# A change to a kernel

A Trainium2 kernel in raw Bass. Each change is traced through the code before it is run; then its result is given, and at the end why.

## The inputs

From the reference program:

~~~python
D_MODEL = 1024
BATCH = 1
SEQ = 256
DEPTH = 2
GRID_W = 64
CTX_LEN = 256
N_HEADS = 8
N_KV_HEADS = 2
HEAD_DIM = 64
GROUP = N_HEADS // N_KV_HEADS
WINDOW = 128
BLOCK = 128
ROPE_BASE = 10000.0
ROPE_FREQS = HEAD_DIM // 4
CONF_W = 256
CONF_K = 31
SC_W = 256
SC_K = 3
FN_W = 256
FN_GROUPS = 4
FN_GROUP_W = FN_W // FN_GROUPS
N_BRANCH = 4
Q_W = N_HEADS * HEAD_DIM
KV_W = N_KV_HEADS * HEAD_DIM
IN_SIZES = (Q_W, KV_W, KV_W, 2 * CONF_W, SC_W, SC_W, SC_W, FN_W, N_BRANCH * D_MODEL)
IN_W = Q_W + 2 * KV_W + 2 * CONF_W + 3 * SC_W + FN_W + N_BRANCH * D_MODEL
D_FF = 2816
FFN_K = 3
EPS = 1e-6
NEG_INF = -1e30
kernel_name = "hybrid_parallel_mixer_dit_block"
_drawn_inputs = setup_inputs
def setup_inputs(seed: int = 0) -> dict:
    key = jax.random.key(seed)
    ks = jax.random.split(key, 25)
    D = D_MODEL
    def nrm(k, shape, s):
        return jax.random.normal(k, shape, jnp.float32) * s
    return {
        "x": nrm(ks[0], (BATCH, SEQ, D), 1.0),
        "c": nrm(ks[1], (BATCH, D), 1.0),
        "ctx": nrm(ks[2], (BATCH, CTX_LEN, D), 1.0),
        "c_ctx": nrm(ks[3], (D,), 1.0),
        "w_ada": nrm(ks[4], (DEPTH, D, 6 * D), 0.5 * D ** -0.5),
        "b_ada": nrm(ks[5], (DEPTH, 6 * D), 0.02),
        "g_mix": 1.0 + nrm(ks[6], (DEPTH, D), 0.02),
        "w_in": nrm(ks[7], (DEPTH, D, IN_W), D ** -0.5),
        "attn_sink": nrm(ks[8], (DEPTH, N_HEADS), 1.0),
        "conf_dw_w": nrm(ks[9], (DEPTH, CONF_K, CONF_W), CONF_K ** -0.5),
        "conf_dw_b": nrm(ks[10], (DEPTH, CONF_W), 0.02),
        "conf_ln_g": 1.0 + nrm(ks[11], (DEPTH, CONF_W), 0.02),
        "conf_ln_b": nrm(ks[12], (DEPTH, CONF_W), 0.02),
        "sc_w": nrm(ks[13], (DEPTH, SC_K, SC_W), SC_K ** -0.5),
        "w_br_attn": nrm(ks[14], (DEPTH, Q_W, D), Q_W ** -0.5),
        "w_br_conf": nrm(ks[15], (DEPTH, CONF_W, D), CONF_W ** -0.5),
        "w_br_sconv": nrm(ks[16], (DEPTH, SC_W, D), SC_W ** -0.5),
        "w_br_fourier": nrm(ks[17], (DEPTH, FN_W, D), FN_W ** -0.5),
        "w_out": nrm(ks[18], (DEPTH, D, D), D ** -0.5),
        "g_ffn": 1.0 + nrm(ks[19], (DEPTH, D), 0.02),
        "w_up": nrm(ks[20], (DEPTH, D, 2 * D_FF), D ** -0.5),
        "ffn_dw_w": nrm(ks[21], (DEPTH, FFN_K, D_FF), FFN_K ** -0.5),
        "ffn_dw_b": nrm(ks[22], (DEPTH, D_FF), 0.02),
        "w_down": nrm(ks[23], (DEPTH, D_FF, D), D_FF ** -0.5),
        "g_final": 1.0 + nrm(ks[24], (D,), 0.02),
    }
def setup_inputs(seed=0):
    import zlib
    import numpy as np
    out = dict(_drawn_inputs(seed))
    spreads = {}
    factors = {'ctx': 3.307,
     'g_mix': 4.827,
     'attn_sink': 8.0,
     'conf_dw_b': 64.0,
     'conf_ln_g': 200.0,
     'conf_ln_b': 200.0,
     'g_ffn': 20.199,
     'ffn_dw_b': 29.533,
     'g_final': 23.077}
    for name, (base, spread) in spreads.items():
        noise = np.random.default_rng([zlib.crc32(name.encode()), seed]).standard_normal(out[name].shape)
        drawn = base * np.exp(spread * noise) if base else spread * noise
        out[name] = __import__('jax').numpy.asarray(drawn.astype(out[name].dtype))
    for name, factor in factors.items():
        out[name] = (out[name] * factor).astype(out[name].dtype)
    return out
~~~

## The kernel

This version passes the check below. Parts that the changes do not touch are left out, as marked.

~~~python
from contextlib import ExitStack
import concourse.bass as bass
from concourse import mybir
F32 = mybir.dt.float32
F32R = mybir.dt.float32r
BF16 = mybir.dt.bfloat16
ALU = mybir.AluOpType
ACT = mybir.ActivationFunctionType
AX = mybir.AxisListType
P = 128
D = 1024
DEPTH = 2
SEQ = 256
CTX = 256
KD = D // P
N_HEADS = 8
HEAD = 64
Q_W, KV_W = 512, 128
CONF_W, CONF_K = 256, 31
SC_W, SC_K = 256, 3
FN_W = 256
D_FF = 2816
HALF_FF = D_FF // 2 // P
EPS = 1e-6
NT = SEQ + CTX
PAD = (CONF_K - 1) // 2
SLOTS = 4
# ... lines 28 to 31 left out
ADA_L = ADA_A + ADA_B
PHASES = [("in", 18, 8), ("fn", 8, 10), ("sc", 8, 10), ("at", 12, 8), ("cf", 8, 10), ("out", 8, 8),
          ("up0", 22, 8), ("dn0", 8, HALF_FF), ("up1", 22, 8), ("dn1", 8, HALF_FF)]
START, SIZE, LEN = {}, [], {}
for _name, _count, _tiles in PHASES:
    START[_name] = len(SIZE)
    LEN[_name] = _count
    SIZE += [_tiles] * _count
PER_LAYER = len(SIZE)
# ... lines 41 to 59 left out
PLACE = {_f: _p for _p, _f in enumerate(FILLS)}
def ada_vectors(a):
    return 2 if a < ADA_L or a % ADA_L < 16 else 1
ADA_STEPS, _s = {}, 0
for _kind, _a in FILLS:
    if _kind == "ada":
# ... lines 66 to 71 stand in the diff
                  ("ln_g", DEPTH * 2), ("ln_b", DEPTH * 2), ("sc_w", DEPTH * 2 * SC_K),
                  ("ffn_w", DEPTH * 2 * HALF_FF * 3), ("ffn_b", DEPTH * 2 * HALF_FF), ("eps", 1), ("one", 1)]:
    VEC[_name] = _at
    _at += _n
NVEC = _at
MAT, _at = {}, 0
for _name, _n in [("ident", 128), ("mean", 128), ("fold", 32), ("rot", 128), ("chan", 256), ("pos", 1024),
                  ("cos", 256), ("sin", 256)]:
    MAT[_name] = _at
# ... lines 81 to 84 left out
class Step:
    def __init__(self, n, idx, i=None):
        self.n, self.idx, self.i = n, idx, i
        self.slot = n % SLOTS
    def up(self, base, per=4):
        return base if self.i is None else base + per * self.i
# ... lines 91 to 94 left out
def walk(eng, layer, name, step, lead=0, skip=0, keep=0):
    first, count = layer * PER_LAYER + START[name], LEN[name]
# ... lines 97 to 101 left out
    for idx in range(lead, min(skip * SLOTS, count)):
        step(Step(first + idx, idx))
    if groups:
# ... lines 105 to 107 left out
        lead = 0
    for idx in range(max(lead, groups * SLOTS), count):
        step(Step(first + idx, idx))
def program(nc, io):
    ctx = ExitStack()
    with ctx:
        base = -(-nc.sbuf_base // 32) * 32
        top = [base]
        def at(name, shape, dt, offset):
            return nc.alloc_sbuf_tensor_at(name, [P] + shape, dt, offset=offset)
        def place(name, shape, dt=F32):
            size = 4
            for s in shape:
                size *= s
            offset = top[0]
            top[0] += -(-size // 32) * 32
            return at(name, shape, dt, offset)
        SLOT = HALF_FF * P
        raw = place("raw", [SLOTS, SLOT])
        w_hi = place("w_hi", [SLOTS, SLOT], F32R)
        w_lo = place("w_lo", [SLOTS, SLOT], F32R)
        sum_off = top[0]
        ada_sum = place("ada_sum", [2, KD * P])
        X = place("X", [KD, NT])
        h_off = top[0]
        h_hi = place("h_hi", [KD, NT], F32R)
        h_lo = place("h_lo", [KD, NT], F32R)
        y_off = top[0]
        y_hi = place("y_hi", [8, NT], F32R)
        y_lo = place("y_lo", [8, NT], F32R)
        yc_hi = place("yc_hi", [2, NT], F32R)
        yc_lo = place("yc_lo", [2, NT], F32R)
        top[0] = max(top[0], y_off + 4 * (16 * NT + 2 * NT + 2 * 2 * (SEQ + 2)))
        q_off = top[0]
        q = place("q", [4, NT])
# ... lines 143 to 154 left out
        csil_wide = at("csil_wide", [KD, 32], F32, t_off + 4 * NT * 2)
        mod = place("mod", [2, ADA_L, 2])
        gsc = place("gsc", [2, 2, KD])
        nsink = place("nsink", [DEPTH * N_HEADS])
        small = place("small", [2, 6, 2])
        band = at("band", [3, P], BF16, top[0])
        top[0] += 2 * 3 * P
        root_col = place("root_col", [NT // P])
        ada_part = place("ada_part", [2, P * KD // 32])
        assert top[0] <= nc.sbuf_usable_end, (top[0], nc.sbuf_usable_end)
        mg_hi = at("mg_hi", [KD, NT], F32R, y_off)
        mg_lo = at("mg_lo", [KD, NT], F32R, y_off + 4 * KD * NT)
# ... lines 167 to 172 stand in the diff
        pc = at("pc", [2, NT], F32, y_off + 4 * 16 * NT)
        cx = at("cx", [2, 2, SEQ + 2], F32, y_off + 4 * 18 * NT)
        tmp = [at(f"tmp{b}", [NT], F32, t_off + 4 * NT * b) for b in range(2)]
        sig = [at(f"sig{b}", [NT], F32, t_off + 4 * NT * (2 + b)) for b in range(2)]
        qsig = [q[:, b, :] for b in range(2)]
        gtmp = [at(f"gtmp{b}", [NT], F32, sum_off + 4 * NT * b) for b in range(2)]
        gsig = [at(f"gsig{b}", [NT], F32, sum_off + 4 * NT * (2 + b)) for b in range(2)]
        assert 4 * NT * 4 <= 4 * 2 * KD * P
        y_out = at("y_out", [KD, SEQ], F32, h_off)
        psA = [ctx.enter_context(nc.psum_tensor(f"psA{b}", [P, 512], F32)) for b in range(4)]
        psB = [ctx.enter_context(nc.psum_tensor(f"psB{b}", [P, 512], F32)) for b in range(4)]
# ... lines 184 to 195 left out
        def sem(name):
            return ctx.enter_context(nc.semaphore(name))
        raw_full = [sem(f"raw_full{s}") for s in range(SLOTS)]
        first_in = [sem(f"first_in{c}") for c in range(KD)]
        first_mm, first_row, first_turn, first_mod, wide_zero = map(sem, (
            "first_mm", "first_row", "first_turn", "first_mod", "wide_zero"))
        first_sq, first_sum = sem("first_sq"), sem("first_sum")
        mats_late = sem("mats_late")
        x_full = [sem(f"x_full{j}") for j in range(4)]
        mats_in, vecs_in, x_again, stored = map(sem, ("mats_in", "vecs_in", "x_again", "stored"))
        band_in, band_done, gated = map(sem, ("band_in", "band_done", "gated"))
        head_done, rest_done = sem("head_done"), sem("rest_done")
        chunk_done = sem("chunk_done")
        evac = sem("evac")
        ada_acc, reduced = sem("ada_acc"), sem("ada_reduced")
        folded, v_mm, v_done, inv_col, spread, sq_last, half_done, x_half = map(sem, (
            "folded", "v_mm", "v_done", "inv_col", "spread", "sq_last", "half_done", "x_half"))
        tap_pool = sem("tap_pool")
        csil_done, nsink_done, mod_done, gsc_done = map(sem, ("csil_done", "nsink_done", "mod_done", "gsc_done"))
        sq_done, sq_sum, stat, root, inv, ht, h_head, h_rest = map(sem, (
            "sq_done", "sq_sum", "stat", "root", "inv", "ht", "h_head", "h_rest"))
        pads, rot, rope, fc_mm, fc, fn_mm, fn_head, fn_rest = map(sem, (
            "pads", "rot", "rope", "fc_mm", "fc", "fn_mm", "fn_head", "fn_rest"))
        sc_step, sc_head, sc_rest, sigd = map(sem, ("sc_step", "sc_head", "sc_rest", "sigd"))
        s_mm, negm, expd, den, pn, t_mm, pt, o_mm, o_head, o_rest = map(sem, (
            "s_mm", "negm", "expd", "den", "pn", "t_mm", "pt", "o_mm", "o_head", "o_rest"))
        tap, ln_mean, ln_xc, ln_sq, ln_var, ln_root, ln_inv, ln_n, ln_silu, ln_head, ln_rest = map(sem, (
# ... lines 223 to 228 stand in the diff
        def V(name, i):
            return vec[:, VEC[name] + i:VEC[name] + i + 1]
        def Vd(name, i):
            return vec[:, bass.ds(VEC[name] + i, 1)]
        def streams(layer):
# ... lines 234 to 240 left out
        def f_in(layer, c):
            return X[:, c, 0:NT] if layer == 0 else X[:, c, SEQ:NT]
        def pb(layer, c):
            return X[:, 6 + c, 0:NT] if layer == 0 else X[:, 6 + c, SEQ:NT]
# ... lines 245 to 250 left out
        NB = [len(batches(0)), len(batches(1))]
        B0 = [0, NB[0]]
        def at_place(layer, place, late):
            count, every = NB[layer], 1 + layer
# ... lines 255 to 267 left out
        def _(sp):
# ... lines 269 to 280 left out
            for j in range(4):
                sp.dma_start(X[:, 2 * j:2 * j + 2, :], io["x"][:, 2 * j:2 * j + 2, :]).then_inc(x_full[j], 16)
# ... lines 283 to 292 left out
            for layer in range(DEPTH):
                for name, _, tiles in PHASES:
                    src = io[f"w_{name}{layer}"]
                    def load(st):
# ... lines 297 to 300 left out
                        dst = raw[:, p % SLOTS, 0:tiles * P]
# ... lines 302 to 321 left out
        def _(pool):
# ... lines 323 to 326 left out
            for layer in range(DEPTH):
                if layer:
                    pool.wait_ge(chunk_done, PER_LAYER)
                    pool.memset(cx[:, :, :, :], 0.0).then_inc(pads, 1)
                    pool.memset(glu[:, :, :, :], 0.0).then_inc(pads, 1)
                S = streams(layer)
# ... lines 333 to 336 left out
                pool.wait_ge(evac, n0 + 14)
# ... lines 338 to 352 left out
                dst = both(acc[:, 1, 0:T], T)
                c0 = POOL_STEPS * layer
                pool.wait_ge(sc_step, s0 + 12)
                pool.wait_ge(evac, n0 + LEN["in"])
                for j in range(CONF_K):
                    w = V("conf_w", TAPS * layer + CONF_K + j)
                    src = glu[:, 1, 0:S, j:j + SEQ]
# ... lines 360 to 364 left out
                    pool.tensor_scalar(part, src, w, 0.0, ALU.mult, ALU.add).then_inc(tap_pool, 1)
                    pool.wait_ge(tap_pool, c0 + 2 * j + 1)
                    pool.tensor_tensor(dst, dst, part, ALU.add).then_inc(tap_pool, 1)
                def add(n, idx, o, src):
                    pool.wait_ge(evac, n + idx + 1)
                    dst = branch_sum(layer, o)
                    pool.tensor_tensor(dst, dst, src[:, 0:T], ALU.add).then_inc(m_sum, 1)
# ... lines 372 to 378 left out
                for f in range(2):
                    p0 = HALF_FF * (2 * layer + f)
                    def hidden_rest(st):
                        if st.idx % 2:
                            pair, b = st.idx // 2, (st.idx // 2) % 2
                            pool.wait_ge(hid_head, st.up(p0 + pair + 1, 2))
                            dst = hid_lo[:, bass.ds(st.up(pair, 2), 1), 0:T].rearrange("p a t -> p (a t)")
                            src = hid_hi[:, bass.ds(st.up(pair, 2), 1), 0:T].rearrange("p a t -> p (a t)")
                            pool.tensor_tensor(dst, sig[b][:, 0:T], src.bitcast(F32), ALU.subtract)\
                                .then_inc(hid_rest, 1)
                    walk(pool, layer, f"up{f}", hidden_rest)
        @block.tensor
        def _(pe):
            def product(out, st, tile, hi, lo, first, last):
                w0 = w_hi[:, st.slot, tile * P:(tile + 1) * P]
                w1 = w_lo[:, st.slot, tile * P:(tile + 1) * P]
# ... lines 395 to 400 stand in the diff
                    pe.wait_ge(evac, st.up(st.n - SLOTS + 1))
            def from_h(st, T, out):
                for kk in range(KD):
                    mm = product(out, st, kk, h_hi[:, kk, 0:T], h_lo[:, kk, 0:T], kk == 0, kk == KD - 1)
                return mm
# ... lines 406 to 422 left out
            def reduce_group(g, bank):
                vs = ada_vectors(8 * g)
                pe.wait_ge(folded, POS[g] + 1)
                for j in range(4):
                    rows = slice(32 * j, 32 * j + 32)
                    out = bank[rows, 0:2 * KD].rearrange("p (v c) -> p v c", v=2)[:, 0:vs, :]
                    part = ada_part[:, 0:vs, :].rearrange("p v (c j) -> p v c j", j=4)[:, :, :, j]
                    mm = pe.matmul(out, M("fold", 32), part, start=True, stop=True)
                mm.then_inc(reduced, 1)
            def reduce_in_front(st):
                if st.i is None and st.n in REDUCE:
                    pe.wait_ge(evac, st.n - SLOTS + 1)
                    reduce_group(REDUCE[st.n], psB[st.n % 2])
# ... lines 436 to 442 stand in the diff
                    begin(st)
                splits = [slice(0, T)] if r is None else [slice(SEQ * s, SEQ * (s + 1)) for s in range(T // SEQ)]
                for s, cols in enumerate(splits):
                    for kk in range(count):
                        if r is not None and s == 0 and kk == 3 and norm_streams(r) > 1:
# ... lines 448 to 455 stand in the diff
                begin(st)
                for s, bank in enumerate((psA[st.slot], psB[1])):
                    cols = slice(SEQ * s, SEQ * (s + 1))
                    for kk in range(count):
                        mm = product(bank[:, cols], st, kk, hi[:, kk, cols], lo[:, kk, cols],
                                     kk == 0, kk == count - 1)
                    mm.then_inc(chunk_done if s else half_done, 1)
            def mean_square(r, s):
                if s:
                    pe.wait_ge(root, normed(r, 0))
                for last, squares in enumerate((sqa, sqb)):
# ... lines 467 to 498 left out
            for at_ in range(KD + max(FIRST_LAG)):
                if at_ + 1 < KD:
                    first_product(at_ + 1)
                if at_ < KD:
                    pe.wait_ge(h_rest, 2 * (at_ + 1))
                for j in range(FIRST_LEAD):
                    kk = at_ - FIRST_LAG[j]
                    if 0 <= kk < KD:
# ... lines 507 to 510 left out
                        if kk == KD - 1:
                            mm.then_inc(chunk_done, 1)
                    if j == 0 and at_ + 1 < KD:
                        turn_first(at_ + 1)
            for layer in range(DEPTH):
# ... lines 516 to 528 left out
                def fourier_positions():
                    pe.wait_ge(fc, fc0 + T // P)
                    for s in range(streams(layer)):
                        for c in range(2):
                            out = psB[2 * s + c][:, 0:SEQ]
                            for h in range(2):
                                mid = f_mid(layer, 2 * s + h)
                                for part in range(2):
                                    mm = pe.matmul(out, mid[:, c, part * P:(part + 1) * P],
                                                   M("pos", SEQ, 512 * h + 256 * part),
# ... lines 539 to 545 stand in the diff
                    if not (layer and idx == 5):
                        begin(st)
                    if layer and idx == 4:
                        pair = [st, Step(n0 + 5, 5)]
                        begin(pair[1])
                        for s in range(2):
                            cols = slice(SEQ * s, SEQ * (s + 1))
                            if s:
                                pe.wait_ge(h_rest, 32 * layer + 16)
                            for one in pair:
                                for kk in range(KD):
                                    mm = product(psA[one.slot][:, cols], one, kk, h_hi[:, kk, cols],
                                                 h_lo[:, kk, cols], kk == 0, kk == KD - 1)
                                if s:
                                    mm.then_inc(chunk_done, 1)
# ... lines 561 to 567 stand in the diff
                        for b in range(NT // P):
                            mm = pe.transpose(psB[2][:, b * P:(b + 1) * P], sig[0][:, b * P:(b + 1) * P], M("ident"))
                        mm.then_inc(v_mm, 1)
                    if 6 <= idx < 11:
                        j = idx - 6
                        if layer == 0 and j == 0:
                            pe.wait_ge(mats_late, 16)
                        pe.wait_ge(evac, n0 + j + 1)
                        if j >= 2:
                            pe.wait_ge(rope, 15 * layer + 3 * (j - 2) + 1)
                        src = q[:, j, 0:SEQ] if j < 4 else k_all[:, 0:SEQ]
# ... lines 579 to 585 left out
                def scores(k):
# ... lines 587 to 589 left out
                    if k == 0:
                        pe.wait_ge(rope, 15 * (layer + 1))
                        pe.wait_ge(v_done, layer + 1)
                        pe.wait_ge(evac, n0 + 16)
# ... lines 594 to 637 left out
                def merge(st, hi, lo, tiles, place, mix, wait):
# ... lines 639 to 649 left out
                    mm.then_inc(chunk_done, 1)
                for idx in range(LEN["fn"]):
                    st = Step(n0 + START["fn"] + idx, idx)
                    pe.wait_ge(sigd, 34 * layer + 2 + max(idx - 1, 0))
                    pe.wait_ge(evac, n0 + LEN["in"])
# ... lines 655 to 662 left out
                for idx in range(LEN["at"]):
# ... lines 664 to 666 left out
                    if part < 2:
# ... lines 668 to 678 left out
                        mm.then_inc(chunk_done, 1)
                        if idx == 0:
                            attend(16)
                    else:
                        if group == 0:
                            pe.wait_ge(o_rest, b0 + len(un))
                            pe.wait_ge(evac, m0)
                        elif group == 1:
                            pe.wait_ge(ln_xc, 2 * layer + 2)
                        elif group == 2:
                            pe.wait_ge(ln_root, layer + 1)
                            pe.wait_ge(evac, m0 + 3)
                        else:
                            pe.wait_ge(evac, m0 + 6)
# ... lines 693 to 696 left out
                        mm.then_inc(chunk_done, 1)
# ... lines 698 to 703 left out
                    if idx == 6:
                        pe.wait_ge(ln_sq, 2 * layer + 2)
                        pe.wait_ge(evac, m0 + 3)
# ... lines 707 to 709 left out
                for idx in range(LEN["cf"]):
# ... lines 711 to 713 left out
                    pe.wait_ge(evac, m0 + 9 if idx < 2 else st.n - 1)
                    merge(st, yc_hi, yc_lo, 2, None, psB[st.n % 2], [(ln_rest, 2 * layer + 2)])
                def project(st):
                    if st.idx == KD - 1 and T == NT:
                        last_by_stream(st, mg_hi, mg_lo, KD)
                        return
# ... lines 720 to 741 stand in the diff
                        walk(pe, layer, "up1", lift, skip=straight)
                    def lower(st):
                        if st.idx == KD - 1 and T == NT and f == 1:
                            last_by_stream(st, hid_hi, hid_lo, HALF_FF)
                            return
# ... lines 747 to 758 stand in the diff
        def _(act):
            def head(st, tiles):
                if st.i is None and st.n + AHEAD >= TOTAL:
                    return
                r, full = st.filled("w", AHEAD)
                act.wait_ge(raw_full[r], full)
                if st.n >= 1:
                    act.wait_ge(chunk_done, st.up(st.n))
                s = (st.n + AHEAD) % SLOTS
                act.activation(w_hi[:, s, 0:tiles * P], raw[:, r, 0:tiles * P], ACT.Copy).then_inc(head_done, 1)
# ... lines 769 to 772 left out
            def square(count, o, T, direct, before):
                if before is not None:
                    act.wait_ge(*before)
                if count % 8 >= 2:
                    act.wait_ge(sq_sum, 6 * (count // 8 - 1) + count % 8 - 1)
                src = X[:, o, 0:T] if isinstance(o, int) else X[:, bass.ds(o, 1), 0:T].rearrange("p a t -> p (a t)")
                act.activation((sqa if direct else sqb)[:, 0:T], src, ACT.Square).then_inc(sq_done, 1)
            def last_squares(r, written):
                early_table(ACT.Sqrt)
                act.wait_ge(sq_sum, 6 * r)
                for s in range(norm_streams(r)):
                    cols = slice(SEQ * s, SEQ * (s + 1))
                    if written:
                        act.wait_ge(*written[s])
                    act.activation(sqb[:, cols], X[:, KD - 1, cols], ACT.Square).then_inc(sq_last, 1)
# ... lines 788 to 792 left out
            def norm(layer, which):
# ... lines 794 to 796 left out
                for s in range(norm_streams(r)):
                    cols = slice(s * SEQ, (s + 1) * SEQ)
                    for kk in range(KD):
# ... lines 800 to 802 left out
                        act.activation(h_hi[:, kk, cols], tmp[kk % 2][:, cols], ACT.Identity,
                                       bias=mod[:, layer, 24 * which + kk, s:s + 1]).then_inc(h_head, 1)
# ... lines 805 to 811 left out
            for kk in range(KD):
# ... lines 813 to 817 left out
                act.activation(buf[:, 0:NT], X[:, kk, 0:NT], ACT.Square).then_inc(first_sq, 1)
# ... lines 819 to 823 left out
            for c in range(KD):
# ... lines 825 to 830 left out
                for s in range(2):
                    cols = slice(s * SEQ, (s + 1) * SEQ)
# ... lines 833 to 835 left out
            for layer in range(DEPTH):
# ... lines 837 to 911 left out
                def gate(name, b, place=None):
                    def step(st):
# ... lines 914 to 922 left out
                        if name == "fn" and st.idx in (4, 5):
                            c = st.idx - 4
                            act.wait_ge(sc_step, 12 * layer + 6 * (c + 1))
                            act.activation(y_hi[:, 2 + c, 0:T], pc[:, c, 0:T], ACT.Copy).then_inc(sc_head, 1)
# ... lines 927 to 929 left out
                def merged_head(o):
                    act.wait_ge(m_sum, 24 * layer + 16 + o + 1)
                    act.activation(mg_hi[:, o, 0:T], branch_sum(layer, o), ACT.Copy, scale=0.5).then_inc(m_head, 1)
# ... lines 933 to 937 left out
                for idx in range(LEN["at"]):
# ... lines 939 to 958 left out
                    if part < 2:
                        act.wait_ge(chunk_done, st.n + 1)
                        act.wait_ge(evac, m0 - 1 + part if group == 0 else m0 + 3 * (group - 1))
# ... lines 962 to 981 left out
                for f in range(2):
                    p0 = HALF_FF * (2 * layer + f)
                    def hidden_head(n, pair, b):
                        act.wait_ge(evac, n)
                        dst = hid_hi[:, bass.ds(pair, 1), 0:T].rearrange("p a t -> p (a t)")
                        act.activation(dst, sig[b][:, 0:T], ACT.Copy).then_inc(hid_head, 1)
                    def lift(st):
                        head(st, size(st, layer, f"up{f}"))
                        pair, b = st.idx // 2, (st.idx // 2) % 2
# ... lines 991 to 999 stand in the diff
                            act.wait_ge(evac, st.up(st.n))
                            act.activation(tmp[b][:, 0:T], tmp[b][:, 0:T], ACT.Silu).then_inc(silu, 1)
                    walk(act, layer, f"up{f}", lift, skip=1 if layer else LEN["up0"], keep=AHEAD)
                    hidden_head(n0 + START[f"dn{f}"], HALF_FF - 1, (HALF_FF - 1) % 2)
                    if f == 0:
                        walk(act, layer, "dn0", lambda st: head(st, size(st, layer, "dn0")), keep=AHEAD)
                    else:
                        for idx in range(LEN["dn1"]):
                            squares("dn1", 2 * layer + 2)(Step(n0 + START["dn1"] + idx, idx))
            norm_root(2 * DEPTH)
        @block.vector
        def _(dve):
            def rest(st, tiles):
# ... lines 1013 to 1016 left out
                dve.wait_ge(head_done, st.up(st.n + AHEAD + 1))
                dve.tensor_tensor(w_lo[:, s, 0:tiles * P], raw[:, r, 0:tiles * P],
                                  w_hi[:, s, 0:tiles * P].bitcast(F32), ALU.subtract).then_inc(rest_done, 1)
            def size(st, name):
                return SIZE[START[name]] if st.i is not None else SIZE[(st.n + AHEAD) % PER_LAYER]
            def ada_step(a):
# ... lines 1023 to 1030 left out
                for vv in range(ada_vectors(a)):
                    w, dst, c = raw[:, p % SLOTS, 0:KD * P], ada_sum[:, vv, :], csil[:, kk, vv:vv + 1]
# ... lines 1033 to 1047 left out
            def read_mod(g, bank):
# ... lines 1049 to 1052 left out
                ps = bank[:, 0:2 * KD].rearrange("p (v c) -> p v c", v=2)
# ... lines 1054 to 1073 left out
            def add_square(count, T):
                r, o = divmod(count, 8)
                if 0 < o < 7:
# ... lines 1077 to 1079 left out
                    dve.tensor_tensor(sqa[:, 0:T], sqa[:, 0:T], sqb[:, 0:T], ALU.add).then_inc(sq_sum, 1)
            def inverse_root(r, s):
                dve.wait_ge(root, normed(r, s))
                dve.reciprocal(root_col[:, 2 * s:2 * s + 2], root_col[:, 2 * s:2 * s + 2]).then_inc(inv_col, 1)
                dve.wait_ge(inv_col, normed(r, s))
                for b in range(2 * s, 2 * s + 2):
# ... lines 1086 to 1095 stand in the diff
                    inverse_root(r, 0)
                dve.wait_ge(gsc_done, r)
                for s in range(norm_streams(r)):
                    h0 = 16 * r + KD * s
                    cols = slice(s * SEQ, (s + 1) * SEQ)
                    dve.wait_ge(spread, normed(r, s))
                    for kk in range(KD + 1):
                        if r == 2 and s == 1 and kk in SPLIT_IN_NORM:
                            if kk:
                                query(Step(PER_LAYER + SPLIT_IN_NORM[kk] - 1, SPLIT_IN_NORM[kk] - 1))
                            rest(Step(PER_LAYER + SPLIT_IN_NORM[kk], SPLIT_IN_NORM[kk]), SIZE[AHEAD])
                        if kk < KD:
                            if kk >= 2:
                                dve.wait_ge(h_rest, h0 + kk - 1)
                            dve.scalar_tensor_tensor(tmp[kk % 2][:, cols], X[:, kk, cols],
                                                     gsc[:, which, s, kk:kk + 1], spread_bank[s][:, cols],
                                                     ALU.mult, ALU.mult).then_inc(ht, 1)
# ... lines 1113 to 1115 left out
                        if kk >= 1:
                            c = kk - 1
                            dve.wait_ge(h_head, h0 + c + 1)
                            dve.scalar_tensor_tensor(h_lo[:, c, cols], tmp[c % 2][:, cols],
                                                     mod[:, layer, 24 * which + c, s:s + 1],
                                                     h_hi[:, c, cols].bitcast(F32), ALU.add, ALU.subtract)\
                                .then_inc(h_rest, 1)
# ... lines 1123 to 1144 left out
            for c in range(KD):
                dve.wait_ge(first_turn, c + 1)
                dve.tensor_scalar(mod[:, 0, c, :], psB[2][:, 0:2], V("b_ada", c), None, ALU.add)
                dve.tensor_scalar(gsc[:, 0, :, c], psB[2][:, 2:4], first_bias[:, c:c + 1], V("g_mix", c),
                                  ALU.add, ALU.mult).then_inc(first_mod, 1)
                dve.wait_ge(first_mod, c + 1)
                if c >= 2:
                    dve.wait_ge(h_rest, 2 * (c - 1))
                for s in range(2):
                    cols = slice(s * SEQ, (s + 1) * SEQ)
                    dve.scalar_tensor_tensor(tmp[c % 2][:, cols], X[:, c, cols], gsc[:, 0, s, c:c + 1],
                                             spread_bank[s][:, cols], ALU.mult, ALU.mult).then_inc(ht, 1)
                for s in range(2):
                    cols = slice(s * SEQ, (s + 1) * SEQ)
                    dve.wait_ge(h_head, 2 * c + s + 1)
                    dve.scalar_tensor_tensor(h_lo[:, c, cols], tmp[c % 2][:, cols], mod[:, 0, c, s:s + 1],
                                             h_hi[:, c, cols].bitcast(F32), ALU.add, ALU.subtract).then_inc(h_rest, 1)
                if c < 2:
                    rest(Step(c + 2 - AHEAD, 0), 8)
            for layer in range(DEPTH):
                n0 = layer * PER_LAYER
                S = streams(layer)
# ... lines 1167 to 1170 left out
                for idx in range(LEN["in"]):
# ... lines 1172 to 1174 left out
                    ps = psA[st.slot]
# ... lines 1176 to 1187 left out
                    if idx in (14, 16):
                        continue
                    dve.wait_ge(chunk_done, st.n + 1)
                    if idx == 4:
                        dve.tensor_copy(k_all[:, :], ps[:, :]).then_inc(evac, 1)
# ... lines 1193 to 1208 stand in the diff
                        dve.tensor_tensor(glu[:, c, 0:S, PAD:PAD + SEQ], both(ps[:, 0:T], T),
                                          both(sig[c][:, 0:T], T), ALU.mult).then_inc(evac, 2)
                    if idx == 8:
                        dve.wait_ge(v_mm, layer + 1)
                        dve.tensor_copy(v[:, :, :].rearrange("p b n -> p (b n)"), psB[2][:, :]).then_inc(v_done, 1)
                    if 6 <= idx < 11:
                        j = idx - 6
                        dst = q[:, j, 0:SEQ] if j < 4 else k_all[:, 0:SEQ]
# ... lines 1217 to 1220 left out
                        dve.tensor_tensor(tmp[j % 2][:, 0:SEQ], psB[1 + 2 * (j % 2)][:, 0:SEQ], M("sin", SEQ),
                                          ALU.mult).then_inc(rope, 1)
                        dve.tensor_tensor(dst, dst, M("cos", SEQ), ALU.mult).then_inc(rope, 1)
                        dve.wait_ge(rope, r + 2)
                        dve.tensor_tensor(dst, dst, tmp[j % 2][:, 0:SEQ], ALU.add).then_inc(rope, 1)
                    ada_behind(st)
                def conv_tap(j):
                    w = V("conf_w", TAPS * layer + j)
                    src, dst = glu[:, 0, 0:S, j:j + SEQ], both(acc[:, 0, 0:T], T)
                    if j == 0:
                        dve.wait_ge(evac, n0 + LEN["in"])
# ... lines 1232 to 1251 left out
                def weight_sum(k):
# ... lines 1253 to 1255 left out
                    dve.tensor_tensor(sm[:, 4, :], sm[:, 2, :], sm[:, 3, :], ALU.add).then_inc(den, 1)
# ... lines 1257 to 1264 left out
                def branch(name, b, place=None):
                    def step(st):
# ... lines 1267 to 1286 left out
                        ps = (psB[st.n % 2] if b == 3 else mix_bank(layer, st.n))[:, 0:T]
# ... lines 1288 to 1305 left out
                def merged_rest(o):
                    dve.wait_ge(m_head, 8 * layer + o + 1)
                    dve.scalar_tensor_tensor(mg_lo[:, o, 0:T], branch_sum(layer, o), 0.5,
                                             mg_hi[:, o, 0:T].bitcast(F32), ALU.mult, ALU.subtract).then_inc(m_rest, 1)
# ... lines 1310 to 1314 left out
                for idx in range(LEN["at"]):
# ... lines 1316 to 1333 left out
                    if part == 2:
                        for half in range(2):
                            o = 2 * group + half
                            if half == 0:
# ... lines 1338 to 1340 left out
                                dve.wait_ge(chunk_done, st.n + 1)
# ... lines 1342 to 1345 left out
                        op.then_inc(evac, 3)
                    if idx == 4:
                        dve.wait_ge(ln_mean, layer + 1)
                        for c in range(2):
                            dve.scalar_tensor_tensor(acc[:, c, 0:T], psB[2][:, 0:T], -float(D // CONF_W),
                                                     acc[:, c, 0:T], ALU.mult, ALU.add).then_inc(ln_xc, 1)
# ... lines 1352 to 1358 left out
                def residual(name, which, r, ada_col):
                    def step(st):
# ... lines 1361 to 1366 left out
                        else:
                            dve.wait_ge(chunk_done, st.up(st.n + 1))
                        o = st.up(st.idx)
                        for s in range(S):
                            bank = psA[st.slot]
                            if by_stream and s == 1:
                                op.then_inc(x_half, 1)
# ... lines 1374 to 1379 stand in the diff
                                g = mod[:, layer, ada_col + st.idx, s:s + 1]
                            else:
                                dst = X[:, bass.ds(o, 1), cols].rearrange("p a t -> p (a t)")
                                src = dst
                                g = mod[:, layer, bass.ds(o + ada_col, 1), s:s + 1].rearrange("p a b -> p (a b)")
                            op = dve.scalar_tensor_tensor(dst, bank[:, cols], g, src, ALU.mult, ALU.add)
                        op.then_inc(evac, 1)
# ... lines 1387 to 1391 left out
                for idx in range(LEN["out"]):
                    residual("out", 1, 2 * layer + 1, 16)(Step(n0 + START["out"] + idx, idx))
                add_square(8 * (2 * layer + 1) + 7, T)
                norm(layer, 1)
                for f in range(2):
                    p0 = HALF_FF * (2 * layer + f)
                    def lift(st):
                        rest(st, size(st, f"up{f}"))
# ... lines 1400 to 1405 stand in the diff
                            t3, p3 = both(tmp[b][:, 0:T], T), both(ps, T)
                            dve.wait_ge(cv, st.up(c0 + 1, 4))
                            dve.scalar_tensor_tensor(t3[:, :, 1:SEQ], p3[:, :, 0:SEQ - 1], Vd("ffn_w", st.up(w, 6)),
                                                     t3[:, :, 1:SEQ], ALU.mult, ALU.add).then_inc(cv, 1)
                            dve.wait_ge(cv, st.up(c0 + 2, 4))
                            dve.scalar_tensor_tensor(t3[:, :, 0:SEQ - 1], p3[:, :, 1:SEQ],
                                                     Vd("ffn_w", st.up(w + 2, 6)), t3[:, :, 0:SEQ - 1],
                                                     ALU.mult, ALU.add).then_inc(evac, 1)
                        else:
# ... lines 1415 to 1420 stand in the diff
                    walk(dve, layer, f"up{f}", lift, skip=1 if layer else LEN["up0"], keep=AHEAD)
                    name = f"dn{f}"
                    if f == 0:
                        walk(dve, layer, name, residual(name, 1, None, 40), keep=AHEAD, skip=LEN[name] if layer == 0 else 0)
                    else:
                        for idx in range(LEN[name]):
# ... lines 1427 to 1430 left out
            for kk in range(KD):
                dve.scalar_tensor_tensor(y_out[:, kk, :], X[:, kk, 0:SEQ], V("g_final", kk), spread_bank[0][:, 0:SEQ],
                                         ALU.mult, ALU.mult).then_inc(fin, 1)
# ... lines 1434 to 1468 left out
def kernel(**inputs):
# ... lines 1470 to 1474 left out
        kk, mm = w.shape
# ... lines 1476 to 1488 left out
    def put(name, cols, off=0):
# ... lines 1490 to 1510 left out
    for layer in range(DEPTH):
        w = a["w_in"][layer]
        at = np.cumsum([0, Q_W, KV_W, KV_W, 2 * CONF_W, SC_W, SC_W, SC_W, FN_W])
# ... lines 1514 to 1526 left out
        up = tiles(a["w_up"][layer]).reshape(2, 2, HALF_FF, KD, P, P)
# ... lines 1528 to 1532 left out
    io = {name: nc.dram_tensor(name, x.shape, F32, kind="ExternalInput").ap() for name, x in arrays.items()}
    io["out"] = nc.dram_tensor("out", (P, KD, SEQ), F32, kind="ExternalOutput").ap()
# ... lines 1535 to 1537 left out
~~~

## The check

Each version is built for the chip and then run in the instruction-level simulator with its race detector on. The run must end, and the outputs must be finite and agree with the reference within bounds. A version can fail by a data race, a semaphore race, a deadlock, NaN or inf, wrong values, a read of memory that it has not written, or a refusal by the build. The simulator fills memory that was never written with NaN and refuses most reads of bytes that still belong to an earlier tile.

## Change 1, to the kernel above

~~~diff
--- before.py
+++ after.py
@@ -66,6 +66,11 @@
         _s += ada_vectors(_a)
         ADA_STEPS[_a] = _s
 AT_ORDER = [(0, 0), (0, 1), (1, 0), (1, 1), (0, 2), (2, 0), (2, 1), (1, 2), (3, 0), (3, 1), (2, 2), (3, 2)]
+JOINED_IN = (0, 1, 2, 3, 6, 7, 8, 10, 12, 13)
+JOINED, _j = {}, 0
+for _name in ("out", "up0", "dn0", "up1", "dn1"):
+    JOINED[_name] = _j
+    _j += LEN[_name]
 VEC, _at = {}, 0
 for _name, _n in [("cc", 2 * KD), ("b_ada", DEPTH * ADA_L), ("g_mix", DEPTH * KD), ("g_ffn", DEPTH * KD),
                   ("g_final", KD), ("sink", DEPTH * N_HEADS), ("conf_w", DEPTH * TAPS), ("conf_b", DEPTH * 2),
@@ -167,6 +172,9 @@
         assert y_off + 4 * NT * 2 * HALF_FF <= t_off
         hid_hi = at("hid_hi", [HALF_FF, NT], F32R, y_off)
         hid_lo = at("hid_lo", [HALF_FF, NT], F32R, y_off + 4 * HALF_FF * NT)
+        h_two = at("h_two", [2, KD, NT], F32R, h_off)
+        mg_two = at("mg_two", [2, KD, NT], F32R, y_off)
+        hid_two = at("hid_two", [2, HALF_FF, NT], F32R, y_off)
         x_in = at("x_in", [KD, NT], F32, q_off)
         ada_first = at("ada_first", [FIRST_SLOTS, KD, 2 * P], F32, y_off)
         assert y_off + 4 * FIRST_SLOTS * KD * 2 * P <= q_off + 4 * 5 * NT
@@ -223,6 +231,7 @@
             "tap", "ln_mean", "ln_xc", "ln_sq", "ln_var", "ln_root", "ln_inv", "ln_n", "ln_silu", "ln_head",
             "ln_rest"))
         m_sum, m_head, m_rest = map(sem, ("m_sum", "m_head", "m_rest"))
+        joined = sem("joined")
         cv, silu, hid_head, hid_rest, fin = map(sem, ("cv", "silu", "hid_head", "hid_rest", "fin"))
         def M(name, n=128, off=0):
             return mat[:, MAT[name] + off:MAT[name] + off + n]
@@ -395,6 +404,20 @@
                 pe.matmul(out, w0, hi, start=first, stop=False)
                 pe.matmul(out, w0, lo, start=False, stop=False)
                 return pe.matmul(out, w1, hi, start=False, stop=last)
+            def pair_product(bank, st, tile, two, first, last):
+                w0 = w_hi[:, st.slot, tile * P:(tile + 1) * P]
+                w1 = w_lo[:, st.slot, tile * P:(tile + 1) * P]
+                wide_out = bank[:, :].rearrange("p (a t) -> p a t", a=2)
+                if not last:
+                    pe.matmul(wide_out, w0, two, start=first, stop=False)
+                mm = pe.matmul(bank[:, 0:SEQ], w1, two[:, 0, :], start=False, stop=False)
+                if last:
+                    mm = pe.matmul(wide_out, w0, two, start=first, stop=True)
+                return mm
+            def chunk_product(layer, st, kk, two, cols, first, last):
+                if layer:
+                    return pair_product(psA[st.slot], st, kk, two[:, :, kk, cols], first, last)
+                return product(psA[st.slot][:, cols], st, kk, two[:, 0, kk, cols], two[:, 1, kk, cols], first, last)
             def begin(st):
                 pe.wait_ge(rest_done, st.up(st.n + 1))
                 if st.n >= SLOTS:
@@ -436,7 +459,7 @@
             def reduction_read(st, late=0):
                 if st.i is None and st.n - late in REDUCE:
                     pe.wait_ge(mod_done, POS[REDUCE[st.n - late]] + 1)
-            def lead(layer, name, T, count, hi, lo, ready, r=None):
+            def lead(layer, name, T, count, two, ready, r=None):
                 first = layer * PER_LAYER + START[name]
                 sts = [Step(first + j, j) for j in range(AHEAD)]
                 for st in sts:
@@ -448,8 +471,7 @@
                             spread_inverse(r, 1)
                         pe.wait_ge(ready[0], ready[1] + count * s + kk + 1)
                         for st in sts:
-                            mm = product(psA[st.slot][:, cols], st, kk, hi[:, kk, cols], lo[:, kk, cols],
-                                         kk == 0, kk == count - 1)
+                            mm = chunk_product(layer, st, kk, two, cols, kk == 0, kk == count - 1)
                             if kk == count - 1 and s == len(splits) - 1:
                                 mm.then_inc(chunk_done, 1)
             def last_by_stream(st, hi, lo, count):
@@ -539,7 +561,7 @@
                                                    start=(h == 0 and part == 0), stop=(h == 1 and part == 1))
                             mm.then_inc(fn_mm, 1)
                 if layer:
-                    lead(layer, "in", T, KD, h_hi, h_lo, (h_rest, 32 * layer), 2 * layer)
+                    lead(layer, "in", T, KD, h_two, (h_rest, 32 * layer), 2 * layer)
                 for idx in range(AHEAD if layer else FIRST_LEAD, LEN["in"]):
                     st = Step(n0 + idx, idx)
                     reduce_in_front(st)
@@ -561,7 +583,12 @@
                     if layer and idx in (4, 5):
                         continue
                     cols = NT if idx in (4, 5) else T
-                    from_h(st, cols, psA[st.slot][:, 0:cols]).then_inc(chunk_done, 1)
+                    if layer and idx in JOINED_IN:
+                        for kk in range(KD):
+                            mm = chunk_product(layer, st, kk, h_two, slice(0, T), kk == 0, kk == KD - 1)
+                        mm.then_inc(chunk_done, 1)
+                    else:
+                        from_h(st, cols, psA[st.slot][:, 0:cols]).then_inc(chunk_done, 1)
                     reduction_read(st, 1)
                     if idx == 7:
                         pe.wait_ge(evac, n0 + 6)
@@ -720,22 +747,23 @@
                     reduce_in_front(st)
                     begin(st)
                     for kk in range(KD):
-                        mm = product(psA[st.slot][:, 0:T], st, kk, mg_hi[:, kk, 0:T], mg_lo[:, kk, 0:T],
-                                     kk == 0, kk == KD - 1)
+                        mm = chunk_product(layer, st, kk, mg_two, slice(0, T), kk == 0, kk == KD - 1)
                     mm.then_inc(chunk_done, 1)
                     reduction_read(st, 1)
-                lead(layer, "out", T, KD, mg_hi, mg_lo, (m_rest, 8 * layer))
+                lead(layer, "out", T, KD, mg_two, (m_rest, 8 * layer))
                 walk(pe, layer, "out", project, lead=AHEAD)
                 norm_stat(2 * layer + 1)
                 for f in range(2):
                     def lift(st):
                         reduce_in_front(st)
                         begin(st)
-                        from_h(st, T, psA[st.slot][:, 0:T]).then_inc(chunk_done, 1)
+                        for kk in range(KD):
+                            mm = chunk_product(layer, st, kk, h_two, slice(0, T), kk == 0, kk == KD - 1)
+                        mm.then_inc(chunk_done, 1)
                         reduction_read(st, 1)
                     straight = LEN["up0"] if layer == 0 else 0
                     if f == 0:
-                        lead(layer, "up0", T, KD, h_hi, h_lo, (h_rest, 16 * (2 * layer + 1)),
+                        lead(layer, "up0", T, KD, h_two, (h_rest, 16 * (2 * layer + 1)),
                              2 * layer + 1)
                         walk(pe, layer, "up0", lift, lead=AHEAD, skip=straight)
                     else:
@@ -747,12 +775,11 @@
                         reduce_in_front(st)
                         begin(st)
                         for c in range(HALF_FF):
-                            mm = product(psA[st.slot][:, 0:T], st, c, hid_hi[:, c, 0:T], hid_lo[:, c, 0:T],
-                                         c == 0, c == HALF_FF - 1)
+                            mm = chunk_product(layer, st, c, hid_two, slice(0, T), c == 0, c == HALF_FF - 1)
                         mm.then_inc(chunk_done, 1)
                         reduction_read(st, 1)
                     name = f"dn{f}"
-                    lead(layer, name, T, HALF_FF, hid_hi, hid_lo, (hid_rest, HALF_FF * (2 * layer + f)))
+                    lead(layer, name, T, HALF_FF, hid_two, (hid_rest, HALF_FF * (2 * layer + f)))
                     walk(pe, layer, name, lower, lead=AHEAD, skip=LEN[name] if layer == 0 else 0)
             norm_stat(2 * DEPTH)
         @block.scalar
@@ -991,9 +1018,13 @@
                         if st.idx % 2 == 0:
                             if st.i is not None or st.idx:
                                 hidden_head(st.up(st.n), st.up(pair - 1, 2), 1 - b)
-                            act.wait_ge(chunk_done, st.up(st.n + 1))
+                            if layer:
+                                act.wait_ge(joined, st.up(JOINED[f"up{f}"] + st.idx + 1))
+                            else:
+                                act.wait_ge(chunk_done, st.up(st.n + 1))
                             act.wait_ge(evac, st.up(st.n - 2))
-                            act.activation(tmp[b][:, 0:T], psA[st.slot][:, 0:T], ACT.Identity,
+                            act.activation(tmp[b][:, 0:T], tmp[b][:, T:2 * T] if layer else psA[st.slot][:, 0:T],
+                                           ACT.Identity,
                                            bias=Vd("ffn_b", st.up(p0 + pair, 2)),
                                            scale=Vd("ffn_w", st.up(3 * (p0 + pair) + 1, 6))).then_inc(cv, 1)
                         else:
@@ -1086,10 +1117,15 @@
                     op = dve.tensor_scalar(sqb[:, b * P:(b + 1) * P], M("ident"), root_col[:, b:b + 1], float(D),
                                            ALU.mult, ALU.mult)
                 op.then_inc(inv, 1)
+            def gather(st, dst):
+                bank = psA[st.slot]
+                if st.n < PER_LAYER:
+                    return dve.tensor_copy(dst, bank[:, 0:NT])
+                return dve.tensor_reduce(dst, bank[:, :].rearrange("p (a t) -> p t a", a=2), AX.X, ALU.add)
             def query(st):
                 T = SEQ * streams(st.n // PER_LAYER)
                 dve.wait_ge(chunk_done, st.n + 1)
-                dve.tensor_copy(q[:, st.idx, 0:T], psA[st.slot][:, 0:T]).then_inc(evac, 1)
+                gather(st, q[:, st.idx, 0:T]).then_inc(evac, 1)
             def norm(layer, which):
                 r = 2 * layer + which
                 if r:
@@ -1193,16 +1229,16 @@
                     elif idx == 5:
                         dve.tensor_copy(sig[0][:, :], ps[:, :]).then_inc(evac, 1)
                     elif idx < 8:
-                        dve.tensor_copy(f_in(layer, idx - 6), ps[:, 0:T]).then_inc(evac, 1)
+                        gather(st, f_in(layer, idx - 6)).then_inc(evac, 1)
                     elif idx in (8, 10):
-                        dve.tensor_copy(pc[:, (idx - 8) // 2, 0:T], ps[:, 0:T]).then_inc(evac, 1)
+                        gather(st, pc[:, (idx - 8) // 2, 0:T]).then_inc(evac, 1)
                     elif idx in (9, 11):
                         c = (idx - 9) // 2
                         dve.wait_ge(evac, st.n)
                         dve.tensor_tensor(cx[:, c, 0:S, 1:1 + SEQ], both(ps[:, 0:T], T), both(pc[:, c, 0:T], T),
                                           ALU.mult).then_inc(evac, 1)
                     elif idx in (12, 13):
-                        dve.tensor_copy(pb(layer, idx - 12), ps[:, 0:T]).then_inc(evac, 1)
+                        gather(st, pb(layer, idx - 12)).then_inc(evac, 1)
                     else:
                         c = (idx - 15) // 2
                         dve.wait_ge(sigd, 34 * layer + c + 1)
@@ -1374,6 +1410,12 @@
                                 dve.wait_ge(chunk_done, st.n + 1)
                                 bank = psB[1]
                             cols = slice(s * SEQ, (s + 1) * SEQ)
+                            if layer:
+                                src = X[:, bass.ds(o, 1), cols].rearrange("p a t -> p (a t)")
+                                g = mod[:, layer, bass.ds(o + ada_col, 1), s:s + 1].rearrange("p a b -> p (a b)")
+                                dve.scalar_tensor_tensor(src, bank[:, SEQ:NT], g, src, ALU.mult, ALU.add)\
+                                    .then_inc(joined, 1)
+                                dve.wait_ge(joined, st.up(JOINED[name] + st.idx + 1))
                             old = x_in if layer == 0 and name == "out" else X
                             if st.i is None:
                                 dst, src = X[:, st.idx, cols], old[:, st.idx, cols]
@@ -1400,6 +1442,10 @@
                         pair, b = st.idx // 2, (st.idx // 2) % 2
                         ps = psA[st.slot][:, 0:T]
                         dve.wait_ge(chunk_done, st.up(st.n + 1))
+                        if layer:
+                            gather(st, tmp[b][:, T:2 * T] if st.idx % 2 == 0 else sig[b][:, T:2 * T])\
+                                .then_inc(joined, 1)
+                            ps = (tmp if st.idx % 2 == 0 else sig)[b][:, T:2 * T]
                         if st.idx % 2 == 0:
                             w = 3 * p0 + 3 * pair
                             c0 = 2 * p0 + 2 * pair
@@ -1415,6 +1461,8 @@
                             dve.wait_ge(silu, st.up(p0 + pair + 1, 2))
                             if st.i is not None or pair >= 2:
                                 dve.wait_ge(hid_rest, st.up(p0 + pair - 1, 2))
+                            if layer:
+                                dve.wait_ge(joined, st.up(JOINED[f"up{f}"] + st.idx + 1))
                             dve.tensor_tensor(sig[b][:, 0:T], ps, tmp[b][:, 0:T], ALU.mult).then_inc(evac, 1)
                         if layer == 0:
                             ada_behind(st)
~~~

### Trace

1. Hunks in order.
 - `JOINED_IN` and the `JOINED` offsets are new: out 0, up0 8, dn0 30, up1 38, dn1 60.
 - `h_two`, `mg_two` and `hid_two` are new views over h_off and y_off.
 - Semaphore `joined` is new.
 - `pair_product` and `chunk_product` use all 512 columns of `psA[slot]` in layer 1.
 - `lead` takes `two`.
 - The "in" chunks of `JOINED_IN`, `project`, `lift` and `lower` call `chunk_product`.
 - ACT's even `lift` reads `tmp[b][:, T:2*T]` after `joined`.
 - DVE's `gather` replaces the copies for queries and idx 6, 7, 8, 10, 12, 13.
 - `residual` gets a first add of `bank[:, SEQ:NT]`.
 - DVE's `lift` gathers into the upper halves of `tmp` and `sig`.

2. Do the views match the pairs they stand for? One [KD, NT] array takes 4·8·512 = 16384 bytes, a multiple of 32, and `h_hi` and `h_lo` are placed in succession. So `h_two[:, 1]` is `h_lo`. `mg_lo` sits at `y_off + 4 * KD * NT`, which is plane 1 of `mg_two`. `hid_lo` sits at `y_off + 4 * HALF_FF * NT`, which is plane 1 of `hid_two`. No storage is added. Plane steps are 4096 and 5632 elements, below the 16-bit limit, and they are element steps inside a partition, as the Trainium skill's SBUF page requires.

3. Is the accumulation right? Take kk = 0. `pe.matmul(wide_out, w0, two, start=first, stop=False)` has 2·256 = 512 moving columns and one 2 KiB bank of output, which is the limit and legal. It clears the bank's bits, overwrites all 512 columns and sets the bits. Then `w1` times hi adds into columns 0:256.
 - kk = 3: the wide product adds, then the narrow one adds.
 - kk = 7: the narrow one adds first, then the wide one with `start=first`, which is False, and `stop=True`.
 - Columns 0:256 hold w0·hi + w1·hi and columns 256:512 hold w0·lo. Their sum is the old three-term product.
 - The returned `mm` is the last matmul. The PSUM page says a second `first_mm` in an open group would lose sums; there is one start per bank here.

4. Could the steps of `lead` disturb each other? PER_LAYER is 18+8+8+12+8+8+22+8+22+8 = 122, so layer 1 starts at slot 2. The lead chunks hold different slots and therefore different banks. For T = 256 and r = 2, `splits` has one entry, 0:256. The wait on `h_rest` or its counterpart covers the hi and lo of that kk, because the lo write itself waits for the hi write.

5. Does every joined "in" chunk have a consumer that adds both halves? Indices 0 to 3 go to `query`, inside `norm` for those printed; the call for the rest lies in lines left out. Indices 6 and 7, 8 and 10, 12 and 13 go to `gather` in the printed branches. Indices 9, 11 and 14 to 17 are absent from `JOINED_IN`, still use `from_h` on 0:T, and are read as `ps[:, 0:T]`. Indices 4 and 5 keep the two-stream path and full-width copies. The sets agree.

6. Is `gather` legal? In layer 1 the PSUM input is [128, 256, 2] and axis X folds the pair. The output is fp32 SBUF of 256 columns: `q[:, idx, 0:T]`, `X[:, c, SEQ:NT]`, `pc[:, c, 0:T]`. There is one PSUM input, as the PSUM page asks of VectorE. In layer 0, T is 512, so the copy of `0:NT` equals the old one. `st.n < PER_LAYER` tests the base index; loop parts are added only through `st.up`. The argument order of `tensor_reduce` cannot be checked against a printed call; this stays a small residual risk.

7. Do the `joined` counts agree? Layer 1 has S = 1. "out" raises it once per chunk, 1 to 8. up0 idx 0 gives 9, and ACT waits 8 + 0 + 1 = 9. up0 idx 21 gives 30. dn0 idx 0 waits 31, up1 idx 0 waits 39, and dn1 idx 7 waits 60 + 7 + 1 = 68. In loops `st.up` adds 4 per trip, the number of chunks a trip handles. Only DVE increments, and each consumer waits for an exact total, so no foreign increment can meet a wait.

8. Is the residual's in-place pair ordered? The first `scalar_tensor_tensor` writes X, `.then_inc(joined, 1)` follows, and `dve.wait_ge(joined, ...)` precedes the second read of X. That is the semaphore the Vector page names as one cure between same-engine writer and reader. The scalar `g` is formed as in the existing loop branch. `bank` is `psA[st.slot]`, since the stream split belongs to T == NT. `evac` follows only the second operation, so neither the bank nor X is released early.

9. Does the even `lift` read `tmp` upper after it is written? DVE gathers and raises `joined`; ACT waits on it and then raises `cv`. DVE's shifted taps wait on `cv`, so they too follow the gather. The input at `T:2*T` is columns 256:512 of a 512-column tile.
 - Overwrite, pair p after p−2, same b: ACT's old read was met by DVE's `cv` wait. The last tap raised `evac`, which ACT's Silu awaited, and DVE awaited `silu` in the odd chunk of p−2. The gather comes after that.

10. Does the odd `lift` overwrite `sig` upper too early? Its new gather precedes the `hid_rest` wait, which looks suspicious. Pool and ACT read only `sig[b][:, 0:T]`, however, so that wait concerns the lower half. The old reader of the upper half is DVE's multiply of pair p−2, which raised `evac`. ACT's `hidden_head` in pair p waits for a later `evac` before raising `cv`, and DVE awaited that `cv` in the even chunk. The new multiply waits for `joined` as well. Both are ordered.

11. Do other users hold those halves? `norm` r = 2 used columns 256:512 of `tmp` on DVE and ACT, long before up0, with `h_rest` consumed by PE since. idx 5 used `sig[0]` for transposes, finished before `v_done`. `csil_wide` covers only `sig[0]` columns 0:256, and the gathers start at column 256. Layer 0 already used full-width `tmp` and `sig` in the same phases.

12. Is the upper half of `psA[slot]` free when PE writes it? `begin` waits `evac` to n − 3 for the slot's former chunk, and every joined consumer raises `evac` after, or behind a wait on, its gather. Some bank definitions are left out. Bank use by number is unchanged, and a PSUM collision goes by bank and quadrant, so the wider columns open no new bank pairing.

13. Can a wait circle arise? ACT's even `lift` waits for DVE's gather, which needs only `chunk_done` and earlier DVE work. DVE's wait for `cv` comes after the gather. `rest` for the next weights still precedes it and needs `head_done`, which ACT issues at the top of `lift`. No cycle shows.

14. Weighing: no fault is found. The riskiest new access is ACT's read of `tmp[b][:, T:2*T]`, closed by `act.wait_ge(joined, st.up(JOINED[f"up{f}"] + st.idx + 1))`. The remaining doubt lies in omitted lines, the idx 0 to 3 consumers and the reduce call's form. The forecast is a pass.

Verdict before the run: it passes the check (chance of passing: 84 in 100).

### Result

The version read memory that it had not written, or went out of bounds.

~~~text
RuntimeError: Attempt to read data for sbuf tensor mg_two_85 (id: 42) accessed memory that's potentially conflicting with
  - mg_hi_80 (line 122, 
~~~

## Trying a fix

The message, cut after `line 122, `, refuses a read through `mg_two_85` because its bytes conflict with `mg_hi_80`; line 122 is the allocation inside `at`. ACT writes `mg_hi[:, o, 0:T]` and DVE writes `mg_lo`, but the new `lead(layer, "out", T, KD, mg_two, ...)` makes `chunk_product` read a third allocation, even in layer 0. Equal addresses do not make one tensor: the bytes still belong to their writer. The lines `h_two = at(...)`, `mg_two = at(...)` and `hid_two = at(...)` set this off. The "h" and "hid" pairs have the same slip and come later. A repair has to give writers and wide readers one allocation each. Turning the old names into slices of it, as `qsig` slices `q`, reaches every user, left-out lines included, without editing each one.

~~~diff
--- before.py
+++ after.py
@@ -136,6 +136,6 @@
         X = place("X", [KD, NT])
         h_off = top[0]
-        h_hi = place("h_hi", [KD, NT], F32R)
-        h_lo = place("h_lo", [KD, NT], F32R)
+        h_two = place("h_two", [2, KD, NT], F32R)
+        h_hi, h_lo = h_two[:, 0, :, :], h_two[:, 1, :, :]
         y_off = top[0]
         y_hi = place("y_hi", [8, NT], F32R)
@@ -168,12 +168,9 @@
         ada_part = place("ada_part", [2, P * KD // 32])
         assert top[0] <= nc.sbuf_usable_end, (top[0], nc.sbuf_usable_end)
-        mg_hi = at("mg_hi", [KD, NT], F32R, y_off)
-        mg_lo = at("mg_lo", [KD, NT], F32R, y_off + 4 * KD * NT)
+        mg_two = at("mg_two", [2, KD, NT], F32R, y_off)
+        mg_hi, mg_lo = mg_two[:, 0, :, :], mg_two[:, 1, :, :]
         assert y_off + 4 * NT * 2 * HALF_FF <= t_off
-        hid_hi = at("hid_hi", [HALF_FF, NT], F32R, y_off)
-        hid_lo = at("hid_lo", [HALF_FF, NT], F32R, y_off + 4 * HALF_FF * NT)
-        h_two = at("h_two", [2, KD, NT], F32R, h_off)
-        mg_two = at("mg_two", [2, KD, NT], F32R, y_off)
         hid_two = at("hid_two", [2, HALF_FF, NT], F32R, y_off)
+        hid_hi, hid_lo = hid_two[:, 0, :, :], hid_two[:, 1, :, :]
         x_in = at("x_in", [KD, NT], F32, q_off)
         ada_first = at("ada_first", [FIRST_SLOTS, KD, 2 * P], F32, y_off)
~~~

Every write and read of the three pairs now goes through one allocation per pair, so the conflict closes for "mg", "h" and "hid". Addresses and the space total are unchanged: `h_two` takes 32768 bytes, as the two placed arrays did. The new risks are `bass.ds` indexing of a slice, as in `hid_hi[:, bass.ds(pair, 1), 0:T]`, and a layer 1 fault that the early stop hid. Neither shows in the printed lines, so a pass is likelier than not. Chance of passing: 76 in 100.

The patched version passed the check.

The run confirms that one allocation per pair passes, `bass.ds` indexing of a slice and layer 1's gathers included; the patched version was not run on a chip. Addresses and order stay as they were, so the patch quiets the ownership check over the same program and gives up nothing of the change. That every left-out user of the old names would work on a slice rested on lines that are not printed. The "h" and "hid" hunks had no run of their own.

## Why change 1 failed

The rule is the stated check, "refuses most reads of bytes that still belong to an earlier tile", with ownership kept per tensor. Before the change each pair was written and read under its own names. On a chip the operand is a start address with steps, as the SBUF page states, and `m_rest` covers both writes, so the right bytes would likely be read; not run.

The trace in hindsight. Step 2 went wrong. It took equal addresses as enough and never asked under which name the bytes were written. The printed lines show `.activation(mg_hi[:, o, 0:T]` as writer against `two[:, 0, kk, cols]` as reader, with separate `at(...)` allocations. `chunk_product` reads the new name in layer 0 as well, so all three pairs would be met there.

Step 14 ranked `tmp[b][:, T:2*T]` as the riskiest access, though that one keeps its tensor; the three views were riskier. Its "no fault is found" was false, and it put the remaining doubt in omitted lines while the fault stood in printed ones. Step 4's 122 recounts correctly. The order and count arguments of steps 7 to 10 hold, and the patched version passes with their lines untouched.

To carry over. When a change reads existing bytes through a newly allocated overlapping tensor, check that the writers use that same tensor or a slice of it; matching addresses and semaphores do not satisfy a checker that tracks ownership by tensor.
